# A change to a kernel

A Trainium2 kernel in Tile. Each change is traced through the code before it is run; then its result is given, and at the end why.

## The inputs

From the reference program:

~~~python
D_MODEL = 2048
BATCH = 1
SEQ = 256
DEPTH = 1
HEAD_DIM = 128
A_HEADS = 4
MOBA_BLOCK = 256
MOBA_TOPK = 3
MOBA_Q_CHUNK = 64
B_HEADS = 4
FOX_Q_BLOCK = 128
CONV_CH = 512
CONV_WIDTH = 31
D_Q_HEADS = 8
D_KV_HEADS = 2
D_HEAD_DIM = 64
WINDOW = 128
N_BUCKETS = 32
MAX_DISTANCE = 1024
N_BIAS_HEADS = A_HEADS + D_Q_HEADS
N_BRANCHES = 4
D_FF = -(-8 * D_MODEL // (3 * 256)) * 256
RMS_EPS = 1e-6
LN_EPS = 1e-5
A_W = A_HEADS * HEAD_DIM
B_W = B_HEADS * HEAD_DIM
D_QW = D_Q_HEADS * D_HEAD_DIM
D_KVW = D_KV_HEADS * D_HEAD_DIM
IN_SPLITS = (A_W, A_W, A_W, B_W, B_W, B_W, B_HEADS, 2 * CONV_CH, D_QW, D_KVW, D_KVW, N_BRANCHES * D_MODEL)
IN_OFFSETS = tuple(int(v) for v in np.cumsum(IN_SPLITS)[:-1])
IN_W = int(sum(IN_SPLITS))
kernel_name = 'hybrid_gated_moba_fox_conformer_swa'
_drawn_inputs = setup_inputs
def setup_inputs(seed: int = 0) -> dict:
    key = jax.random.key(seed)
    ks = jax.random.split(key, 24)
    d = D_MODEL
    return {
        'x': _normal(ks[0], (BATCH, SEQ, d), 1.0),
        'c': _normal(ks[1], (BATCH, d), 1.0),
        'rel_bias': _normal(ks[2], (N_BUCKETS, N_BIAS_HEADS), 0.5),
        'w_mod': _normal(ks[3], (DEPTH, d, 6 * d), 0.5 * d ** -0.5),
        'b_mod': _normal(ks[4], (DEPTH, 6 * d), 0.02),
        'mix_norm_pre': 1.0 + _normal(ks[5], (DEPTH, d), 0.05),
        'mix_norm_post': 1.0 + _normal(ks[6], (DEPTH, d), 0.05),
        'w_in': _normal(ks[7], (DEPTH, d, IN_W), d ** -0.5),
        'fox_bias': jax.random.uniform(ks[8], (DEPTH, B_HEADS), jnp.float32, minval=1.0, maxval=4.0),
        'conv_w': _normal(ks[9], (DEPTH, CONV_WIDTH, CONV_CH), CONV_WIDTH ** -0.5),
        'conv_b': _normal(ks[10], (DEPTH, CONV_CH), 0.02),
        'conv_ln_g': 1.0 + _normal(ks[11], (DEPTH, CONV_CH), 0.05),
        'conv_ln_b': _normal(ks[12], (DEPTH, CONV_CH), 0.02),
        'sinks': _normal(ks[13], (DEPTH, D_Q_HEADS), 1.0),
        'w_branch_a': _normal(ks[14], (DEPTH, A_W, d), A_W ** -0.5),
        'w_branch_b': _normal(ks[15], (DEPTH, B_W, d), B_W ** -0.5),
        'w_branch_c': _normal(ks[16], (DEPTH, CONV_CH, d), CONV_CH ** -0.5),
        'w_branch_d': _normal(ks[17], (DEPTH, D_QW, d), D_QW ** -0.5),
        'w_out': _normal(ks[18], (DEPTH, d, d), d ** -0.5),
        'ffn_norm_pre': 1.0 + _normal(ks[19], (DEPTH, d), 0.05),
        'ffn_norm_post': 1.0 + _normal(ks[20], (DEPTH, d), 0.05),
        'w_ffn_gate': _normal(ks[21], (DEPTH, d, D_FF), d ** -0.5),
        'w_ffn_up': _normal(ks[22], (DEPTH, d, D_FF), d ** -0.5),
        'w_ffn_down': _normal(ks[23], (DEPTH, D_FF, d), D_FF ** -0.5),
    }
def setup_inputs(seed=0):
    import zlib
    import numpy as np
    out = dict(_drawn_inputs(seed))
    spreads = {}
    factors = {'mix_norm_pre': 3.018,
     'mix_norm_post': 3.629,
     'conv_b': 7.81,
     'conv_ln_g': 5.115,
     'conv_ln_b': 27.658,
     'sinks': 22.089,
     'ffn_norm_pre': 2.962,
     'ffn_norm_post': 4.12}
    for name, (base, spread) in spreads.items():
        noise = np.random.default_rng([zlib.crc32(name.encode()), seed]).standard_normal(out[name].shape)
        drawn = base * np.exp(spread * noise) if base else spread * noise
        out[name] = __import__('jax').numpy.asarray(drawn.astype(out[name].dtype))
    for name, factor in factors.items():
        out[name] = (out[name] * factor).astype(out[name].dtype)
    return out
~~~

## The kernel

This version passes the check below.

~~~python
from contextlib import ExitStack
import numpy as np
import concourse.bass as bass
import concourse.bacc as bacc
import concourse.tile as tile
from concourse import mybir
from concourse.bass_utils import run_bass_kernel_spmd
F32 = mybir.dt.float32
F32R = mybir.dt.float32r
AF = mybir.ActivationFunctionType
ALU = mybir.AluOpType
PSUM = bass.MemoryType.PSUM
DRAM = bass.MemoryType.DRAM
P = 128
T = 256
D = 2048
KD = D // P
FF = 5632
KF = FF // P
NF = FF // 512
RMS_EPS = 1e-6
LN_EPS = 1e-5
TAPS = 31
NEG = -3.0e38
NRAW = 4
NSPLIT = 5
NSLOT = 30
STAGES = ((0, 2), (2, 4), (4, 6), (6, 10), (10, 16))
EARLY_GATES = 4
LAG = 2
LEAD = 2
HOP = 3
MLEAD = 1
MAXBG = 2
BUDGET = 1.0
CUT = 0
F_FIRST = 4
F_EARLY = 14
POOL_BACK = 28
POOL_EVERY = 2
ORDER = (2, 0, 1, 3)
PROJ = ("cg", "ca", "dkv", "aq", "ak", "av", "bq", "bk", "bv", "dq")
def _tiles(w):
    k, n = w.shape
    return np.ascontiguousarray(w.reshape(k // P, P, n // 512, 512).transpose(2, 1, 0, 3))
def _cols(v):
    return np.ascontiguousarray(v.reshape(-1, P).T)
def layout(i):
    w_in = np.asarray(i["w_in"])[0]
    off = np.cumsum([0, 512, 512, 512, 512, 512, 512, 4, 1024, 512, 128, 128])
    aq, ak, av, bq, bk, bv, bf, cu, dq, dk, dv, gl = off.tolist()
    hp = np.concatenate([np.concatenate([np.arange(64) + 64 * c, np.arange(64) + 64 * (c + 4)]) for c in range(4)])
    a = {}
    starts = {"cg": cu + 512, "ca": cu, "aq": aq, "ak": ak, "av": av, "bq": bq, "bk": bk, "bv": bv}
    mats = []
    for n in PROJ:
        if n == "dkv":
            continue
        cols = dq + hp if n == "dq" else np.arange(starts[n], starts[n] + 512)
        mats.append(w_in[:, cols])
    for b in ORDER:
        for j in range(4):
            s = gl + 2048 * b + 512 * j
            mats.append(w_in[:, s:s + 512])
    a["w_in"] = np.ascontiguousarray(np.stack(mats).reshape(25, KD, P, 512).transpose(0, 2, 1, 3))
    kv = np.concatenate([np.arange(dk, dk + 128), np.arange(dv, dv + 128), np.arange(bf, bf + 4)])
    a["w_kv"] = np.ascontiguousarray(w_in[:, kv].reshape(KD, P, 260).transpose(1, 0, 2))
    br = [np.asarray(i["w_branch_" + n])[0] for n in "abc"] + [np.asarray(i["w_branch_d"])[0][hp]]
    a["w_br"] = np.stack([_tiles(w) for w in br])
    a["w_out"] = _tiles(np.asarray(i["w_out"])[0])
    a["w_gate"] = _tiles(np.asarray(i["w_ffn_gate"])[0])
    a["w_up"] = _tiles(np.asarray(i["w_ffn_up"])[0])
    a["w_down"] = _tiles(np.asarray(i["w_ffn_down"])[0])
    a["w_mod"] = np.ascontiguousarray(np.asarray(i["w_mod"])[0].T).reshape(96, P, 1, D)
    a["x"] = np.ascontiguousarray(np.asarray(i["x"])[0])
    a["c"] = np.ascontiguousarray(np.asarray(i["c"]).reshape(1, D))
    names = ("b_mod", "mix_norm_pre", "ffn_norm_pre", "mix_norm_post", "ffn_norm_post", "conv_b", "conv_ln_g", "conv_ln_b")
    cols = [_cols(np.asarray(i[n])[0]) for n in names]
    cols.append(np.asarray(i["conv_w"])[0].reshape(TAPS, 4, P).transpose(2, 1, 0).reshape(P, 4 * TAPS))
    a["cols"] = np.ascontiguousarray(np.concatenate(cols, axis=1))
    a["sinks"] = np.ascontiguousarray(np.asarray(i["sinks"])).reshape(1, 8)
    a["fox_b"] = np.ascontiguousarray(np.asarray(i["fox_bias"])).reshape(1, 4)
    a["rel_bias"] = np.ascontiguousarray(np.asarray(i["rel_bias"]))
    f = np.float32
    a["k_ident"] = np.eye(P, dtype=f)
    a["k_tri"] = np.triu(np.ones((P, P), f))
    a["k_sel"] = np.repeat(np.eye(4, dtype=f)[:, :, None], T, axis=2).reshape(4, 1024)
    dist = 255 - np.arange(384)
    limits = np.array([16, 21, 27, 35, 46, 59, 77, 99, 128, 166, 216])
    dd = np.maximum(dist, 0)
    bucket = np.where(dd < 16, dd, 15 + (dd[:, None] >= limits).sum(1))
    hot = np.zeros((32, 384), f)
    hot[bucket, np.arange(384)] = 1.0
    mask = np.zeros((13, 384), f)
    mask[:, dist < 0] = NEG
    mask[4:12, dist >= 128] = NEG
    a["k_hot"] = hot
    a["k_mask"] = mask
    return a
class Kernel:
    def __init__(self, ctx, tc, a, out):
        self.tc, self.nc, self.a, self.out = tc, tc.nc, a, out
        pool = lambda name, bufs, **k: ctx.enter_context(tc.tile_pool(name=name, bufs=bufs, **k))
        self.const = pool("const", 1)
        self.rawp = pool("rawp", NRAW)
        self.splitp = pool("splitp", NSPLIT)
        self.slotp = pool("slotp", NSLOT)
        self.hrp = pool("hrp", 2)
        self.statp = pool("statp", 15)
        self.accp = pool("accp", 2, space=PSUM)
        self.smallp = pool("smallp", 4, space=PSUM)
        self.dramp = pool("dramp", 1, space=DRAM)
        self.count = 0
        self.units, self.subs = [], []
        self.ahead, self.nxt = 0, 0
        self.bg, self.queue = [], []
        ctx.enter_context(tc.manual_schedule())
    def name(self, s):
        self.count += 1
        return f"{s}_{self.count}"
    def slot(self, dt=F32):
        return self.slotp.tile([P, 1024], dt, name=self.name("slot"), tag="slot")
    def small(self):
        return self.smallp.tile([P, 512], F32, name=self.name("ps"), tag="ps")
    def stat(self, n):
        return self.statp.tile([P, n], F32, name=self.name("st"), tag="st")
    def fixed(self, n, dt=F32):
        return self.const.tile([P, n], dt, name=self.name("cst"))
    def const_in(self, key, eng=None):
        src = self.a[key]
        t = self.const.tile(list(src.shape), F32, name="in_" + key)
        (eng or self.nc.gpsimd).dma_start(t, src)
        return t
    def row_in(self, dst, src, n):
        self.nc.gpsimd.dma_start(dst, bass.AP(tensor=src.tensor, offset=src.offset, ap=[[0, P], [1, n]]))
    def unit(self, ap, nk, n):
        self.units.append({"ap": ap, "n": nk * n, "subs": 0})
        return len(self.units) - 1
    def gemm(self, w, k0, k1, n, lhs, post, tail=0, head=0, spare=0):
        state = {}
        subs = []
        for ka in range(k0, k1, 4):
            kb = min(ka + 4, k1)
            u = self.unit(w[:, ka:kb], kb - ka, n)
            for k in range(ka, kb, 2):
                self.units[u]["subs"] += 1
                subs.append({"kind": "w", "u": u, "off": (k - ka) * n, "n": n, "k": k, "ts": (0, 1), "spare": False})
        self.subs += subs
        last = len(subs) - 1
        groups = [subs[:head]] if head else []
        groups += [[x] for x in subs[head:len(subs) - tail]]
        groups += [subs[-tail:]] if tail else []
        for x in subs[:spare]:
            x["spare"] = True
        for g in groups:
            g[0]["events"] = ev = []
            order = [(0, 1)] if len(g) == 1 else [(0,), (1,)]
            for ts in order:
                for x in g:
                    ev.append(self.event(x, ts, state, k0, k1, n, lhs, post, x is subs[-1]))
    def event(self, s, ts, state, k0, k1, n, lhs, post, last):
        def run():
            self.gemm_pe(s, ts, state, k0, k1, n, lhs)
            if last:
                post(state["acc"], ts)
            if 1 in ts:
                s["wh"] = s["wl"] = None
                self.ahead -= not s["spare"]
        return run
    def gemm_pe(self, s, ts, state, k0, k1, n, lhs):
        nc = self.nc
        k = s["k"]
        if k == k0 and 0 in ts:
            state["acc"] = self.accp.tile([P, 2, 512], F32, name=self.name("acc"), tag="acc")
        acc = state["acc"]
        wh = s["wh"].rearrange("p (k n) -> p k n", k=2)
        wl = s["wl"].rearrange("p (k n) -> p k n", k=2)
        for i in range(2):
            xh, xl = lhs(k + i)
            for t in ts:
                for m, (x, w) in enumerate(((xh, wh), (xh, wl), (xl, wh))):
                    nc.tensor.matmul(acc[:, t, :n], lhsT=x[:, t * P:(t + 1) * P], rhs=w[:, i, :],
                                     start=(k + i == k0 and m == 0), stop=(k + i == k1 - 1 and m == 2))
    def mod(self, idx, tail, first=False):
        u = self.unit(self.a["w_mod"][idx], 1, D)
        self.units[u]["subs"] = 1
        self.subs.append({"kind": "m", "u": u, "idx": idx, "tail": tail, "first": first})
    def load(self, u):
        if u < len(self.units):
            d = self.units[u]
            raw = self.rawp.tile([P, 2048], F32, name=self.name("raw"), tag="raw")
            src = d["ap"].rearrange("p k n -> p (k n)")
            self.nc.sync.dma_start(raw[:, :d["n"]], src)
            d["raw"], d["left"] = raw, d["subs"]
    def split(self, q):
        if q >= len(self.subs):
            return
        nc, s = self.nc, self.subs[q]
        d = self.units[s["u"]]
        raw = d["raw"]
        if s["kind"] == "m":
            nc.vector.tensor_tensor_reduce(raw, raw, self.c_act, scale=1.0, scalar=0.0, op0=ALU.mult, op1=ALU.add,
                                           accum_out=self.mcol[:, s["idx"]:s["idx"] + 1])
            if s["first"]:
                for _ in range(2):
                    self.nxt += 1
                    self.split(self.nxt)
            if s["tail"]:
                s["tail"]()
        else:
            n = 2 * s["n"]
            if s["spare"]:
                wh, wl = self.slot(F32R), self.slot(F32R)
            else:
                wh = self.splitp.tile([P, 1024], F32R, name=self.name("wh"), tag="wh")
                wl = self.splitp.tile([P, 1024], F32R, name=self.name("wl"), tag="wl")
                self.ahead += 1
            r = raw[:, s["off"]:s["off"] + n]
            nc.scalar.activation(wh[:, :n], r, AF.Copy)
            eng = nc.gpsimd if s.get("pool") else nc.vector
            eng.tensor_tensor(wl[:, :n], r, wh[:, :n].bitcast(F32), op=ALU.subtract)
            s["wh"], s["wl"] = wh[:, :n], wl[:, :n]
        d["left"] -= 1
        if d["left"] == 0:
            self.load(s["u"] + NRAW)
    def first_loads(self):
        for u in range(1, NRAW):
            self.load(u)
    def drive(self):
        for q, s in enumerate(self.subs):
            if s["kind"] == "m":
                self.fill()
                continue
            for ev in s.get("events", ()):
                self.fill()
                self.step()
                ev()
            if "post" in s:
                s["post"]()
        while self.bg or self.queue:
            self.step()
    def fill(self):
        while self.nxt < len(self.subs):
            s = self.subs[self.nxt]
            if s["kind"] == "w" and not s["spare"] and self.ahead >= NSPLIT:
                return
            self.split(self.nxt)
            self.nxt += 1
    def spawn(self, g, wait=0):
        self.bg.append([g, wait])
    def step(self):
        spent = 0.0
        while self.queue and sum(len(i) > 2 for i in self.bg) < MAXBG:
            self.bg.append([self.queue.pop(0), 0, True])
        for item in list(self.bg):
            if item[1] > 0:
                item[1] -= 1
                continue
            if spent >= BUDGET:
                continue
            try:
                item[1], cost = next(item[0])
                item[1] -= 1
                spent += cost
            except StopIteration:
                self.bg.remove(item)
    def hilo(self, hi, lo, src, scale=None):
        nc = self.nc
        if scale is None:
            nc.scalar.activation(hi, src, AF.Copy)
            nc.vector.tensor_tensor(lo, src, hi.bitcast(F32), op=ALU.subtract)
        else:
            nc.scalar.activation(hi, src, AF.Copy, scale=scale)
            nc.vector.scalar_tensor_tensor(lo, src, scale, hi.bitcast(F32), op0=ALU.mult, op1=ALU.subtract)
    def rstd(self, sums, width, eps):
        nc = self.nc
        n = sums.shape[-1]
        r = self.stat(1)
        if n > 1:
            nc.vector.reduce_sum(r, sums, axis=mybir.AxisListType.X)
        else:
            nc.vector.tensor_copy(r, sums)
        nc.vector.tensor_scalar(r, r, 1.0 / width, eps, op0=ALU.mult, op1=ALU.add)
        nc.scalar.activation(r, r, AF.Sqrt)
        o = self.stat(1)
        nc.vector.reciprocal(o, r)
        return o
    def setup(self):
        nc = self.nc
        row = self.slot()
        rows = [row, self.slot()]
        for h in range(2):
            nc.sync.dma_start(rows[h][0:1], self.a["c"][:, h * 1024:(h + 1) * 1024])
        self.load(0)
        self.x = {}
        for t in range(2):
            for h in range(2):
                s = self.slot()
                nc.sync.dma_start(s, self.a["x"][t * P:(t + 1) * P, h * 1024:(h + 1) * 1024])
                self.x[t, h] = s
        self.ident = self.const_in("k_ident", nc.scalar)
        cols = self.const_in("cols", nc.scalar)
        at = 0
        for n, w in (("b_mod", 96), ("norm_m", KD), ("norm_f", KD), ("post_m", KD), ("post_f", KD),
                     ("conv_b", 4), ("conv_ln_g", 4), ("conv_ln_b", 4), ("conv_w", 4 * TAPS)):
            setattr(self, n, cols[:, at:at + w])
            at += w
        for n in ("m", "f"):
            setattr(self, "A_" + n, self.fixed(KD))
            setattr(self, "B_" + n, self.fixed(KD))
        self.mcol = self.fixed(96)
        self.ones = self.fixed(P)
        nc.vector.memset(self.ones, 1.0)
        self.c_act = self.fixed(D)
        for h in range(4):
            ps = self.small()
            nc.tensor.matmul(ps, lhsT=self.ones[0:1, :], rhs=rows[h // 2][0:1, (h % 2) * 512:(h % 2) * 512 + 512],
                             start=True, stop=True)
            nc.scalar.activation(self.c_act[:, h * 512:(h + 1) * 512], ps, AF.Silu)
    def setup_late(self):
        nc = self.nc
        self.sinks = self.fixed(8)
        self.row_in(self.sinks, self.a["sinks"], 8)
        self.fox_b = self.fixed(4)
        self.row_in(self.fox_b, self.a["fox_b"], 4)
        self.ln_eps = self.fixed(1)
        nc.vector.memset(self.ln_eps, LN_EPS)
        tab = self.slot()
        nc.vector.memset(tab[:32, :13], 0.0)
        nc.gpsimd.dma_start(tab[:32, :12], self.a["rel_bias"])
        nc.gpsimd.dma_start(tab[:32, 512:896], self.a["k_hot"])
        mask = self.slot()
        nc.gpsimd.dma_start(mask[:13, :384], self.a["k_mask"])
        yield 8, 0.0
        ps = self.small()
        nc.tensor.matmul(ps[:13, :384], lhsT=tab[:32, :13], rhs=tab[:32, 512:896], start=True, stop=True)
        yield 1, 0.0
        nc.vector.tensor_tensor(mask[:13, 512:896], ps[:13, :384], mask[:13, :384], op=ALU.add)
        self.rvec = self.dramp.tile([13, 384], F32, name="rvec")
        nc.gpsimd.dma_start(self.rvec, mask[:13, 512:896])
    def bias_tile(self, h0, n):
        s = self.slot()
        v = s[:, :n * 256].rearrange("p (h k) -> p h k", h=n)
        r = self.rvec[:, :]
        self.nc.gpsimd.dma_start(v, bass.AP(tensor=r.tensor, offset=r.offset + h0 * 384, ap=[[1, P], [384, n], [1, 256]]))
        return v
    def sumsq(self, srcs):
        n = len(srcs)
        st = self.stat(n)
        for i, s in enumerate(srcs):
            junk = self.small()
            w = s.shape[-1]
            self.nc.scalar.activation(junk[:, :w], s, AF.Square, accum_out=st[:, i:i + 1])
        return st
    def x_to_xnT(self):
        nc = self.nc
        self.split(self.nxt)
        self.nxt += 1
        xn, self.xnT = {}, [self.slot().rearrange("p (c t) -> p c t", c=4) for _ in range(4)]
        for t in range(2):
            st = self.sumsq([self.x[t, h][:, s * 512:(s + 1) * 512] for h in range(2) for s in range(2)])
            r = self.rstd(st, D, RMS_EPS)
            for h in range(2):
                nc.vector.tensor_scalar(self.x[t, h], self.x[t, h], r, None, op0=ALU.mult)
        for p in range(8):
            ps = self.small().rearrange("p (c t) -> p c t", c=2)
            for c in range(2):
                k = 2 * p + c
                for t in range(2):
                    nc.tensor.transpose(ps[:, c, t * P:(t + 1) * P],
                                        self.x[t, k // 8][:, (k % 8) * P:(k % 8 + 1) * P], self.ident)
            nc.scalar.activation(self.xnT[p // 2][:, (p % 2) * 2:(p % 2) * 2 + 2], ps, AF.Copy)
        self.x = {}
    def mod_chunk(self, n, k):
        nc = self.nc
        sh, sc = (k, KD + k) if n == "m" else (3 * KD + k, 4 * KD + k)
        A, B = getattr(self, "A_" + n)[:, k:k + 1], getattr(self, "B_" + n)[:, k:k + 1]
        v = self.stat(1)
        nc.vector.tensor_scalar(v, self.mcol[:, sc:sc + 1], self.b_mod[:, sc:sc + 1], 1.0, op0=ALU.add, op1=ALU.add)
        nc.vector.tensor_tensor(A, v, getattr(self, "norm_" + n)[:, k:k + 1], op=ALU.mult)
        nc.vector.tensor_tensor(B, self.mcol[:, sh:sh + 1], self.b_mod[:, sh:sh + 1], op=ALU.add)
        if n == "f":
            return
        if k % 4 == 0:
            self.hT.append(tuple(self.slot(F32R).rearrange("p (c t) -> p c t", c=4) for _ in range(2)))
        if k % 2 == 0:
            self.hraw = self.hrp.tile([P, 2, T], F32, name=self.name("hr"), tag="hr")
        nc.vector.tensor_scalar(self.hraw[:, k % 2], self.xnT[k // 4][:, k % 4], A, B, op0=ALU.mult, op1=ALU.add)
        if k % 2:
            hi, lo = self.hT[k // 4]
            o = k % 4 - 1
            self.hilo(hi[:, o:o + 2], lo[:, o:o + 2], self.hraw)
        if k % 4 == 3:
            self.xnT[k // 4] = None
    def lhs_h(self, k):
        hi, lo = self.hT[k // 4]
        return hi[:, k % 4], lo[:, k % 4]
    def proj_post(self, name, n, first, last):
        def post(acc, ts):
            nc = self.nc
            v = acc[:, :, :n]
            if first:
                self.part[name] = self.slot()[:, :2 * n].rearrange("p (t n) -> p t n", t=2)
                if last and name[0] == "g":
                    nc.scalar.activation(self.part[name], v, AF.Tanh, scale=0.5)
                else:
                    nc.scalar.activation(self.part[name], v, AF.Copy)
            else:
                tmp = self.slot()[:, :2 * n].rearrange("p (t n) -> p t n", t=2)
                nc.scalar.activation(tmp, v, AF.Copy)
                nc.gpsimd.tensor_tensor(self.part[name], self.part[name], tmp, op=ALU.add)
                if last and name[0] == "g":
                    nc.scalar.activation(self.part[name], self.part[name], AF.Tanh, scale=0.5)
            if last:
                self.done_proj(name)
        return post
    def done_proj(self, name):
        self.ready.add(name)
        for key, need, fn in self.waiting[:]:
            if need <= self.ready:
                self.waiting.remove((key, need, fn))
                self.queue.append(fn())
    def conv(self):
        nc = self.nc
        g, a = self.part.pop("cg"), self.part.pop("ca")
        nc.scalar.activation(g, g, AF.Tanh, scale=0.5)
        yield 1, 0.0
        for t in range(2):
            nc.vector.scalar_tensor_tensor(a[:, t], g[:, t], 1.0, a[:, t], op0=ALU.add, op1=ALU.mult)
        g = None
        pads = [self.slot()[:, :572].rearrange("p (c t) -> p c t", c=2) for _ in range(2)]
        for h in pads:
            nc.vector.memset(h[:, :, 0:30], 0.0)
        yield HOP, 1.2
        for i in range(2):
            ps = self.small().rearrange("p (c t) -> p c t", c=2)
            for c in range(2):
                for t in range(2):
                    k = 2 * i + c
                    nc.tensor.transpose(ps[:, c, t * P:(t + 1) * P], a[:, t, k * P:(k + 1) * P], self.ident)
            yield 1, 0.0
            nc.scalar.activation(pads[i][:, :, 30:286], ps, AF.Copy, scale=0.5)
        a = None
        yield 1, 0.0
        out = self.slot().rearrange("p (c t) -> p c t", c=4)
        n = 0
        for j in range(TAPS):
            for c in range(4):
                src = pads[c // 2][:, c % 2, j:j + T]
                w = self.conv_w[:, c * TAPS + j:c * TAPS + j + 1]
                if j == 0:
                    nc.vector.tensor_scalar(out[:, c], src, w, self.conv_b[:, c:c + 1], op0=ALU.mult, op1=ALU.add)
                else:
                    nc.vector.scalar_tensor_tensor(out[:, c], src, w, out[:, c], op0=ALU.mult, op1=ALU.add)
                n += 1
                if n % 4 == 0:
                    yield 1, 1.6
        pads = None
        yield HOP, 0.1
        ps = self.small()
        for c in range(4):
            nc.tensor.matmul(ps[:, :T], lhsT=self.ones, rhs=out[:, c], start=(c == 0), stop=(c == 3))
        yield 1, 0.0
        sq = self.slot().rearrange("p (c t) -> p c t", c=4)
        for c in range(4):
            nc.vector.scalar_tensor_tensor(out[:, c], ps[:, :T], -1.0 / 512, out[:, c], op0=ALU.mult, op1=ALU.add)
            nc.scalar.activation(sq[:, c], out[:, c], AF.Square)
            if c == 1:
                yield 1, 0.7
        yield HOP, 0.7
        ps = self.small()
        for c in range(4):
            nc.tensor.matmul(ps[:, :T], lhsT=self.ones, rhs=sq[:, c], start=(c == 0), stop=(c == 3))
        yield 1, 0.0
        r = sq[:, 0]
        nc.scalar.activation(r, ps[:, :T], AF.Sqrt, scale=1.0 / 512, bias=self.ln_eps)
        nc.vector.reciprocal(sq[:, 1], r)
        yield 1, 0.4
        for c in range(4):
            nc.vector.tensor_tensor(out[:, c], out[:, c], sq[:, 1], op=ALU.mult)
            nc.scalar.activation(out[:, c], out[:, c], AF.Silu, scale=self.conv_ln_g[:, c:c + 1],
                                 bias=self.conv_ln_b[:, c:c + 1])
            if c % 2:
                yield 1, 0.7
        hi, lo = (self.slot(F32R).rearrange("p (c t) -> p c t", c=4) for _ in range(2))
        for c in range(0, 4, 2):
            self.hilo(hi[:, c:c + 2], lo[:, c:c + 2], out[:, c:c + 2])
            yield HOP, 0.6
        self.branch[2] = (hi, lo)
    def flip(self, v):
        step, size = v.ap[-1]
        return bass.AP(tensor=v.tensor, offset=v.offset + (size - 1) * step, ap=list(v.ap)[:-1] + [[-step, size]])
    def feature_major(self, src, n, scale, flip=False):
        nc = self.nc
        dst = self.slot()[:, :n * T].rearrange("p (c t) -> p c t", c=n)
        for c0 in range(0, n, 2):
            m = min(2, n - c0)
            ps = self.small()[:, :m * T].rearrange("p (c t) -> p c t", c=m)
            for c in range(m):
                for t in range(2):
                    nc.tensor.transpose(ps[:, c, t * P:(t + 1) * P], src[:, t, (c0 + c) * P:(c0 + c + 1) * P], self.ident)
            yield 1, 0.0
            if flip:
                nc.scalar.activation(dst[:, c0:c0 + m].rearrange("p c (t q) -> p (c t) q", t=2),
                                     self.flip(ps.rearrange("p c (t q) -> p (c t) q", t=2)), AF.Copy, scale=scale)
            else:
                nc.scalar.activation(dst[:, c0:c0 + m], ps, AF.Copy, scale=scale)
        yield HOP, 0.0
        return dst
    def softmax_probs(self, heads, logits, bias, sink):
        nc = self.nc
        res = {}
        for t in (1, 0):
            L = 256 if t else 128
            pr = self.slot()[:, :4 * L].rearrange("p (h k) -> p h k", h=4)
            mx, sm = self.stat(4), self.stat(4)
            per = 2 if t else 4
            for h0 in range(0, 4, per):
                ps = self.small()[:, :per * L].rearrange("p (h k) -> p h k", h=per)
                for h in range(per):
                    logits(ps[:, h], h0 + h, t, L)
                yield 1, 0.0
                for h in range(per):
                    b = bias(h0 + h)
                    nc.vector.tensor_tensor_reduce(pr[:, h0 + h], ps[:, h], b[:, 256 - L:], scale=1.0, scalar=NEG,
                                                   op0=ALU.add, op1=ALU.max, accum_out=mx[:, h0 + h:h0 + h + 1])
                    if h % 2:
                        yield 1, 0.7
            nm = self.stat(4)
            if sink is not None:
                nc.vector.tensor_tensor(mx, mx, sink, op=ALU.max)
                es = self.stat(4)
                nc.vector.tensor_tensor(es, sink, mx, op=ALU.subtract)
            nc.vector.tensor_scalar(nm, mx, -1.0, None, op0=ALU.mult)
            for h in range(4):
                nc.scalar.activation(pr[:, h], pr[:, h], AF.Exp, bias=nm[:, h:h + 1], accum_out=sm[:, h:h + 1])
            if sink is not None:
                nc.scalar.activation(es, es, AF.Exp)
            yield 1, 0.1
            if sink is not None:
                nc.vector.tensor_tensor(sm, sm, es, op=ALU.add)
            rs = self.stat(4)
            nc.vector.reciprocal(rs, sm)
            for h in range(4):
                nc.vector.tensor_scalar(pr[:, h], pr[:, h], rs[:, h:h + 1], None, op0=ALU.mult)
            yield 1, 0.9
            res[t] = pr
        yield HOP, 0.0
        pt0 = self.slot().rearrange("p (h q) -> p h q", h=4)
        pt1 = self.slot()[:, :512].rearrange("p (h q) -> p h q", h=4)
        for h0 in (0, 2):
            ps = self.small().rearrange("p (h q) -> p h q", h=2)
            for h in range(2):
                nc.tensor.transpose(ps[:, h, :P], res[0][:, h0 + h, :], self.ident)
                nc.tensor.transpose(ps[:, h, P:], res[1][:, h0 + h, :P], self.ident)
            yield 1, 0.0
            nc.scalar.activation(pt0[:, h0:h0 + 2].rearrange("p h (t q) -> p (h t) q", t=2),
                                 self.flip(ps.rearrange("p h (t q) -> p (h t) q", t=2)), AF.Copy)
        ps = self.small().rearrange("p (h q) -> p h q", h=4)
        for h in range(4):
            nc.tensor.transpose(ps[:, h], res[1][:, h, P:], self.ident)
        yield 1, 0.0
        nc.scalar.activation(pt1, self.flip(ps), AF.Copy)
        yield HOP, 0.0
        return pt0, pt1
    def values(self, ps, h, vsrc, c0, n, pt, b):
        nc = self.nc
        pt0, pt1 = pt
        v = lambda s: vsrc[:, s, c0:c0 + n]
        nc.tensor.matmul(ps[b:b + n, :P], lhsT=v(0), rhs=pt0[:, h, :P], start=True, stop=True)
        nc.tensor.matmul(ps[b:b + n, P:], lhsT=v(0), rhs=pt0[:, h, P:], start=True, stop=False)
        nc.tensor.matmul(ps[b:b + n, P:], lhsT=v(1), rhs=pt1[:, h], start=False, stop=True)
    def branch_out(self, i, emit):
        hi, lo = (self.slot(F32R).rearrange("p (c t) -> p c t", c=4) for _ in range(2))
        for c0 in (0, 2):
            ps = self.small().rearrange("p (c t) -> p c t", c=2)
            for c in range(2):
                emit(ps[:, c], c0 + c)
            yield 1, 0.0
            self.hilo(hi[:, c0:c0 + 2], lo[:, c0:c0 + 2], ps)
            yield 1, 0.6
        yield HOP, 0.0
        self.branch[i] = (hi, lo)
    def attn_a(self):
        nc = self.nc
        bias = self.bias_tile(0, 4)
        qT = yield from self.feature_major(self.part.pop("aq"), 4, P ** -0.5, True)
        kT = yield from self.feature_major(self.part.pop("ak"), 4, 1.0)
        def logits(ps, h, t, L):
            nc.tensor.matmul(ps, lhsT=qT[:, h, t * P:(t + 1) * P], rhs=kT[:, h, :L], start=True, stop=True)
        pt = yield from self.softmax_probs(4, logits, lambda h: bias[:, h], None)
        v = self.part.pop("av")
        yield from self.branch_out(0, lambda ps, h: self.values(ps, h, v, h * P, P, pt, 0))
    def attn_b(self):
        nc = self.nc
        kv = self.part["dkv"]
        z = self.stat(8).rearrange("p (t h) -> p t h", t=2)
        u = self.stat(8).rearrange("p (t h) -> p t h", t=2)
        w = self.stat(8).rearrange("p (t h) -> p t h", t=2)
        for t in range(2):
            nc.vector.tensor_tensor(z[:, t], kv[:, t, 256:260], self.fox_b, op=ALU.add)
        nc.vector.tensor_scalar(u, z, -1.0, None, op0=ALU.mult)
        nc.vector.tensor_tensor(u, u, z, op=ALU.max)
        nc.scalar.activation(u, u, AF.Exp, scale=-1.0)
        nc.scalar.activation(w, u, AF.Ln, bias=1.0)
        nc.vector.tensor_scalar(z, z, 0.0, None, op0=ALU.min)
        nc.vector.tensor_tensor(z, z, w, op=ALU.subtract)
        cs = self.slot()
        ss = self.slot()
        sel = ss[:4].rearrange("p (h t) -> p h t", h=4)
        nc.gpsimd.dma_start(ss[:4], self.a["k_sel"])
        tri = cs[:, 512:512 + P]
        nc.gpsimd.dma_start(tri, self.a["k_tri"])
        bias = self.bias_tile(12, 1)
        yield HOP, 0.8
        ps = self.small()
        nc.tensor.matmul(ps[:4, :P], lhsT=z[:, 0], rhs=tri, start=True, stop=True)
        nc.tensor.matmul(ps[:4, P:T], lhsT=z[:, 0], rhs=self.ones, start=True, stop=False)
        nc.tensor.matmul(ps[:4, P:T], lhsT=z[:, 1], rhs=tri, start=False, stop=True)
        yield 1, 0.0
        cum, neg = cs[:4, :T], cs[:4, T:2 * T]
        nc.scalar.activation(cum.rearrange("p (t q) -> p t q", t=2),
                             self.flip(ps[:4, :T].rearrange("p (t q) -> p t q", t=2)), AF.Copy)
        nc.scalar.activation(neg, ps[:4, :T], AF.Copy, scale=-1.0)
        qT = yield from self.feature_major(self.part.pop("bq"), 4, P ** -0.5, True)
        kT = yield from self.feature_major(self.part.pop("bk"), 4, 1.0)
        def logits(ps, h, t, L):
            nc.tensor.matmul(ps, lhsT=qT[:, h, t * P:(t + 1) * P], rhs=kT[:, h, :L], start=True, stop=False)
            nc.tensor.matmul(ps, lhsT=sel[:, h, :P], rhs=neg[:, :L], start=False, stop=False)
            nc.tensor.matmul(ps, lhsT=cum[:, t * P:(t + 1) * P], rhs=sel[:, h, :L], start=False, stop=True)
        pt = yield from self.softmax_probs(4, logits, lambda h: bias[:, 0], None)
        v = self.part.pop("bv")
        yield from self.branch_out(1, lambda ps, h: self.values(ps, h, v, h * P, P, pt, 0))
    def attn_d(self):
        nc = self.nc
        kv = self.part.pop("dkv")
        qT = yield from self.feature_major(self.part.pop("dq"), 4, 64 ** -0.5, True)
        kT = yield from self.feature_major(kv, 1, 1.0)
        pts = []
        for g in range(2):
            bias = self.bias_tile(4 + 4 * g, 4)
            yield 1, 0.0
            def logits(ps, h, t, L):
                nc.tensor.matmul(ps, lhsT=qT[64 * g:64 * g + 64, h, t * P:(t + 1) * P],
                                 rhs=kT[64 * g:64 * g + 64, 0, :L], start=True, stop=True)
            pt = yield from self.softmax_probs(4, logits, lambda h: bias[:, h], self.sinks[:, 4 * g:4 * g + 4])
            pts.append(pt)
        def emit(ps, c):
            for g in range(2):
                self.values(ps, c, kv, P + 64 * g, 64, pts[g], 64 * g)
        yield from self.branch_out(3, emit)
    def y_post(self, j, n, i):
        def post(acc, ts):
            nc = self.nc
            g = self.part.pop(f"g{j}{i}")
            if n == 0:
                self.y[j] = self.slot().rearrange("p (t n) -> p t n", t=2)
                for t in range(2):
                    nc.vector.scalar_tensor_tensor(self.y[j][:, t], g[:, t], 1.0, acc[:, t], op0=ALU.add, op1=ALU.mult)
                return
            for t in range(2):
                nc.vector.scalar_tensor_tensor(g[:, t], g[:, t], 1.0, acc[:, t], op0=ALU.add, op1=ALU.mult)
            for t in range(2):
                nc.vector.tensor_tensor(self.y[j][:, t], self.y[j][:, t], g[:, t], op=ALU.add)
            if n == 3:
                self.spawn(self.to_lhs(self.y.pop(j), self.yT, 0.5), LEAD)
        return post
    def to_lhs(self, src, dst, scale):
        nc = self.nc
        hi, lo = (self.slot(F32R).rearrange("p (c t) -> p c t", c=4) for _ in range(2))
        dst.append((hi, lo))
        for c0 in (0, 2):
            ps = self.small().rearrange("p (c t) -> p c t", c=2)
            for c in range(2):
                for t in range(2):
                    nc.tensor.transpose(ps[:, c, t * P:(t + 1) * P], src[:, t, (c0 + c) * P:(c0 + c + 1) * P], self.ident)
            yield 1, 0.0
            self.hilo(hi[:, c0:c0 + 2], lo[:, c0:c0 + 2], ps, scale)
            yield 1, 0.6
    def gt_tail(self, n, k):
        nc = self.nc
        idx = (2 if n == "m" else 5) * KD + k
        v = self.stat(1)
        nc.vector.tensor_scalar(v, self.mcol[:, idx:idx + 1], self.b_mod[:, idx:idx + 1],
                                getattr(self, "post_" + n)[:, k:k + 1], op0=ALU.add, op1=ALU.mult)
        if k % 4 == 0:
            self.diag = self.hrp.tile([P, 4, P], F32, name=self.name("hr"), tag="hr")
        nc.vector.tensor_scalar(self.diag[:, k % 4], self.ident, v, None, op0=ALU.mult)
        if k % 8 == 0:
            self.gg[n].append(self.slot())
        if k % 4 == 3:
            self.spawn(self.gt_rows(self.gg[n][k // 8][:, (k % 8 - 3) * P:(k % 8 + 1) * P], self.diag), 5)
    def gt_rows(self, dst, diag):
        nc = self.nc
        ps = self.small()
        for i in range(4):
            nc.tensor.matmul(ps[:, i * P:(i + 1) * P], lhsT=self.ones, rhs=diag[:, i], start=True, stop=True)
        yield 1, 0.0
        nc.scalar.activation(dst, ps, AF.Copy)
    def norm_post(self, n, j):
        def post(acc, ts):
            nc = self.nc
            if j == 0:
                self.zs = [self.statp.tile([P, 4], F32, name=self.name("zs"), tag="zs") for _ in range(2)]
                self.zg = {}
                self.dummy = self.stat(1)
                nc.scalar.activation(self.dummy, self.ones[:, 0:1], AF.Sqrt)
            for t in ts:
                if j % 2 == 0:
                    self.zg[t, j // 2] = self.slot()
                junk = self.small()
                nc.scalar.activation(junk, acc[:, t], AF.Square, accum_out=self.zs[t][:, j:j + 1])
                nc.vector.tensor_tensor(self.zg[t, j // 2][:, (j % 2) * 512:(j % 2) * 512 + 512], acc[:, t],
                                        self.gg[n][j // 2][:, (j % 2) * 512:(j % 2) * 512 + 512], op=ALU.mult)
            if j == 3:
                if 1 in ts:
                    self.gg[n] = []
                for t in ts:
                    if n == "m":
                        self.residual_m(t)
                    else:
                        self.residual_f(t)
        return post
    def prefetch_x(self):
        self.xr = {}
        for t in range(2):
            for h in range(2):
                s = self.slot()
                self.nc.gpsimd.dma_start(s, self.a["x"][t * P:(t + 1) * P, h * 1024:(h + 1) * 1024])
                self.xr[t, h] = s
    def residual_m(self, t):
        nc = self.nc
        if t == 0:
            self.x2 = self.dramp.tile([T, D], F32, name="x2")
            self.xn = {}
        else:
            self.yT = []
            self.hT = [tuple(self.slot(F32R).rearrange("p (c t) -> p c t", c=4) for _ in range(2)) for _ in range(4)]
            self.hT_half(0, 0)
            self.hT_half(0, 1)
        r = self.rstd(self.zs[t], D, RMS_EPS)
        st = self.stat(2)
        for h in range(2):
            z, x = self.zg.pop((t, h)), self.xr[t, h]
            nc.vector.scalar_tensor_tensor(x, z, r, x, op0=ALU.mult, op1=ALU.add)
            nc.scalar.activation(z, x, AF.Square, accum_out=st[:, h:h + 1])
            self.xn[t, h] = z
        r2 = self.rstd(st, D, RMS_EPS)
        for h in range(2):
            nc.vector.tensor_scalar(self.xn[t, h], self.xr[t, h], r2, None, op0=ALU.mult)
            nc.gpsimd.dma_start(self.x2[t * P:(t + 1) * P, h * 1024:(h + 1) * 1024], self.xr.pop((t, h)))
    def hT_half(self, t, h):
        nc = self.nc
        for c in (2 * h, 2 * h + 1):
            ps = self.small().rearrange("p (c t) -> p c t", c=4)
            raw = self.hrp.tile([P, 4, P], F32, name=self.name("hr"), tag="hr")
            for i in range(4):
                k = 4 * c + i
                nc.tensor.transpose(ps[:, i], self.xn[t, h][:, (k % 8) * P:(k % 8 + 1) * P], self.ident)
            for i in range(4):
                k = 4 * c + i
                nc.vector.tensor_scalar(raw[:, i], ps[:, i], self.A_f[:, k:k + 1], self.B_f[:, k:k + 1],
                                        op0=ALU.mult, op1=ALU.add)
            hi, lo = self.hT[c]
            self.hilo(hi[:, :, t * P:(t + 1) * P], lo[:, :, t * P:(t + 1) * P], raw)
        self.xn.pop((t, h))
    def residual_f(self, t):
        nc = self.nc
        if t:
            self.uT = []
        r = self.rstd(self.zs[t], D, RMS_EPS)
        for h in range(2):
            z, x = self.zg.pop((t, h)), self.xr.pop((t, h))
            for q in range(2):
                v = slice(q * 512, q * 512 + 512)
                nc.vector.scalar_tensor_tensor(x[:, v], z[:, v], r, x[:, v], op0=ALU.mult, op1=ALU.add)
                nc.sync.dma_start(self.out[t * P:(t + 1) * P, h * 1024 + q * 512:h * 1024 + q * 512 + 512], x[:, v])
    def prefetch_x2(self):
        self.xr = {}
        for t in range(2):
            for h in range(2):
                s = self.slot()
                self.nc.gpsimd.dma_start(s, self.x2[t * P:(t + 1) * P, h * 1024:(h + 1) * 1024])
                self.xr[t, h] = s
    def ffn_gate_post(self, f):
        def post(acc, ts):
            self.silu = self.slot().rearrange("p (t n) -> p t n", t=2)
            self.nc.scalar.activation(self.silu, acc, AF.Silu)
        return post
    def ffn_up_post(self, f):
        def post(acc, ts):
            u, self.silu = self.silu, None
            for t in range(2):
                self.nc.vector.tensor_tensor(u[:, t], u[:, t], acc[:, t], op=ALU.mult)
            if f == NF - 1:
                self.hT = []
            self.spawn(self.to_lhs(u, self.uT, None), LEAD)
        return post
    def lhs_f(self, k):
        if k == 0:
            self.first_k += 1
            if self.first_k == 2:
                self.hT_half(1, 0)
                self.hT_half(1, 1)
        return self.lhs_h(k)
    def lhs_of(self, attr):
        def lhs(k):
            hi, lo = getattr(self, attr)[k // 4]
            return hi[:, k % 4], lo[:, k % 4]
        return lhs
    def plan(self):
        a = self.a
        self.hT, self.part, self.ready = [], {}, set()
        self.first_k = 0
        self.branch, self.y, self.yT, self.uT = {}, {}, [], []
        self.gg = {"m": [], "f": []}
        self.waiting = [("c", {"cg", "ca"}, self.conv), ("a", {"aq", "ak", "av"}, self.attn_a),
                        ("b", {"bq", "bk", "bv", "dkv"}, self.attn_b),
                        ("d", {"dq", "dkv", "bv"}, self.attn_d)]
        widx = {}
        for n in PROJ:
            if n != "dkv":
                widx[n] = len(widx)
        names = list(PROJ)
        gates = [f"g{j}{b}" for b in ORDER for j in range(4)]
        for n in gates:
            widx[n] = len(widx)
        def w_tile(n, k0, k1, first, last):
            width = 260 if n == "dkv" else 512
            w = a["w_kv"] if n == "dkv" else a["w_in"][widx[n]]
            self.gemm(w, k0, k1, width, self.lhs_h, self.proj_post(n, width, first, last))
        def m_chunk(n, k, first=False):
            sh, sc = (k, KD + k) if n == "m" else (3 * KD + k, 4 * KD + k)
            self.mod(sc, None)
            self.mod(sh, lambda: self.mod_chunk(n, k), first)
        def gt(n, k):
            self.mod((2 if n == "m" else 5) * KD + k, lambda: self.gt_tail(n, k))
        def mix(ws, ms, lead=0):
            groups_w, groups_m = [], []
            for lst, fns in ((groups_w, ws), (groups_m, ms)):
                for fn in fns:
                    n0, u0 = len(self.subs), len(self.units)
                    fn()
                    by = {}
                    for s in self.subs[n0:]:
                        by.setdefault(s["u"], []).append(s)
                    lst += [(self.units[u], by[u]) for u in sorted(by)]
                    del self.subs[n0:]
                    del self.units[u0:]
            W, M = max(len(groups_w) - lead, 1), len(groups_m)
            mi = 0
            for wi in range(len(groups_w)):
                self.place(groups_w[wi])
                while mi < M and mi * W < (wi + 1) * M:
                    self.place(groups_m[mi])
                    mi += 1
            while mi < M:
                self.place(groups_m[mi])
                mi += 1
        group = names + gates[:EARLY_GATES]
        for k in range(*STAGES[0]):
            m_chunk("m", k, k == STAGES[0][1] - 1)
        for si, (k0, k1) in enumerate(STAGES):
            nxt = STAGES[si + 1] if si + 1 < len(STAGES) else (0, 0)
            ws = [lambda n=n: w_tile(n, k0, k1, k0 == 0, k1 == KD) for n in group]
            ms = [lambda k=k: m_chunk("m", k) for k in range(*nxt)]
            if not ms:
                ms = [lambda k=k: m_chunk("f", k) for k in range(F_FIRST)]
            mix(ws, ms, MLEAD)
        pool0 = len(self.subs) - POOL_BACK
        def full(n):
            return lambda: w_tile(n, 0, KD, True, True)
        def y_tile(n, j):
            def lhs(k):
                i = ORDER[n]
                while i not in self.branch:
                    self.step()
                hi, lo = self.branch[i]
                return hi[:, k], lo[:, k]
            return lambda: self.gemm(a["w_br"][ORDER[n], j], 0, 4, 512, lhs, self.y_post(j, n, ORDER[n]))
        seq = [full(n) for n in gates[EARLY_GATES:]]
        for n in range(3):
            for j in range(4):
                seq.insert(min(LAG + 8 * n + 2 * j, len(seq)), y_tile(n, j))
        mix(seq[:CUT], [])
        mix(seq[CUT:], [lambda k=k: m_chunk("f", k) for k in range(F_FIRST, F_EARLY)] + [lambda k=k: gt("m", k) for k in range(KD)])
        mix([y_tile(3, j) for j in range(4)], [])
        lhs_y = self.lhs_of("yT")
        def out_tile(n):
            self.gemm(a["w_out"][n], 0, KD, 512, lhs_y, self.norm_post("m", n), tail=4 * (n == 3))
            if n == 1:
                self.subs[-1]["post"] = self.prefetch_x
        mix([lambda n=n: out_tile(n) for n in range(4)], [lambda k=k: m_chunk("f", k) for k in range(F_EARLY, KD)], 5)
        self.pool_range(pool0, len(self.subs))
        def ffn(f):
            self.gemm(a["w_gate"][f], 0, KD, 512, self.lhs_f if f == 0 else self.lhs_h, self.ffn_gate_post(f),
                      head=4 * (f == 0), spare=4 * (f == 0))
            self.gemm(a["w_up"][f], 0, KD, 512, self.lhs_h, self.ffn_up_post(f))
        ffn(0)
        mix([lambda f=f: ffn(f) for f in range(1, 8)], [lambda k=k: gt("f", k) for k in range(KD)])
        for f in range(8, NF):
            ffn(f)
        lhs_u = self.lhs_of("uT")
        def down(n):
            self.gemm(a["w_down"][n], 0, KF, 512, lhs_u, self.norm_post("f", n), tail=4 * (n == 3))
        for n in range(4):
            down(n)
        self.subs[-12]["post"] = self.prefetch_x2
    def pool_range(self, a, b):
        w = [s for s in self.subs[a:b] if s["kind"] == "w"]
        for s in w[::POOL_EVERY]:
            s["pool"] = True
    def place(self, g):
        u, subs = g
        self.units.append(u)
        for s in subs:
            s["u"] = len(self.units) - 1
            self.subs.append(s)
def build(tc, a, out):
    with ExitStack() as ctx:
        k = Kernel(ctx, tc, a, out)
        k.plan()
        k.setup()
        k.first_loads()
        k.x_to_xnT()
        k.spawn(k.setup_late(), 4)
        k.drive()
def kernel(**inputs):
    arrays = layout(inputs)
    nc = bacc.Bacc("TRN2", target_bir_lowering=False, num_devices=1)
    feeds, a = {}, {}
    for n, v in arrays.items():
        feeds[f"in_{n}_dram"] = v
        a[n] = nc.dram_tensor(f"in_{n}_dram", v.shape, mybir.dt.from_np(v.dtype), kind="ExternalInput").ap()
    out = nc.dram_tensor("out_0_dram", (T, D), F32, kind="ExternalOutput").ap()
    with tile.TileContext(nc) as tc:
        build(tc, a, out)
    r = run_bass_kernel_spmd(nc, [feeds], core_ids=[0])
    return r.results[0]["out_0_dram"].reshape(1, T, D)
~~~

## The check

Each version is built for the chip and then run in the instruction-level simulator with its race detector on. The run must end, and the outputs must be finite and agree with the reference within bounds. A version can fail by a data race, a semaphore race, a deadlock, NaN or inf, wrong values, a read of memory that it has not written, or a refusal by the build. The simulator fills memory that was never written with NaN and refuses most reads of bytes that still belong to an earlier tile. Tile gives a tile its slot at its first write; tiles of one tag take their slots in the order in which the code first writes them, while other ready work may be reordered; a deadlock over slots is found when the kernel is built.

## Change 1, to the kernel above

~~~diff
--- before.py
+++ after.py
@@ -26,7 +26,7 @@
 NSPLIT = 5
 NSLOT = 30
 STAGES = ((0, 2), (2, 4), (4, 6), (6, 10), (10, 16))
-EARLY_GATES = 4
+EARLY_GATES = 6
 LAG = 2
 LEAD = 2
 HOP = 3
~~~

### Trace

1. The diff has one hunk: `EARLY_GATES = 4` becomes 6. In `plan` it alters `group = names + gates[:EARLY_GATES]` and `seq = [full(n) for n in gates[EARLY_GATES:]]`. The buffers touched are the `part` tiles of tag "slot" (30 buffers of 4 KiB), and the order of gemms on tag "acc". No semaphore, shape or DRAM address is edited.

2. Are names and weights still matched? `gates` is g02, g12, g22, g32, g00, g10, g20, and so on, and `widx` is filled for all 16 whatever the constant. The early gates gain g00 and g10. `proj_post` applies the Tanh under `last and name[0] == "g"` in both arms, so a staged gate ends with the same function. Values close.

3. Is each gate written before its `part.pop`? With ten full gates the inserts at 2+8n+2j give g20, g30, Y00, g01, Y01, g11, Y02, g21, Y03, g31, Y10, g03, Y11, g13, Y12, g23, Y13, g33, Y20, Y21, Y22, Y23. Y10 pops g00 (early), Y12 pops g20, Y20 pops g01. Every pop follows its write. Branches are guarded by `while i not in self.branch: self.step()`.

4. Does the pool hold the longer lives? Each early gate owns a slot from stage 0. In the last stage, hT holds 8, the projections 10 and the gates 6: 24, plus one `tmp`. During the conv taps, cg and ca give way to two pads and `out`: 8+8+6+3+1 = 26. This closes below 30.

5. Stage 4 has 16 tiles of 3 events, 48 steps. `conv` is queued after event 6, takes taps at steps 14 to 44, and ends at 63. `attn_a` is starved by cost 1.6 until 45, and `attn_b` starts at 64. Gemms then run: g20 at 49–56, g30 at 57–64, Y00 at 65–66, g01 at 67–74, Y01 at 75–76.

6. Step 64, counting only tiles with a later access: hT 8, dkv, av, bq, bk, bv, dq 6, gates 8, probabilities 2, conv branch 2, and cs, ss, bias of b 3: 29. The y tile of Y00 makes 30 for a moment. It fits.

7. Step 76: `branch_out` of a writes `hi` and `lo`. Live before: hT 8, dkv, av, bv, dq 4, gates 8, y 1, conv branch 2, cs, ss, bias 3, qT and kT of b 2, pt0 and pt1 2: 30. Two more make 32. With four early gates the same step has five gates and two y tiles, so 28 plus 2, exactly 30. The old constant therefore sits on the limit here.

8. Can the overflow drain? ACT stops on `hi`. The next values matmuls, at step 77, release pt0, pt1 and av. They need only PE, a second "ps" buffer and weight splits that `fill` queued earlier. If the build lets PE run past the stopped ACT write, this place drains; in strict code order it does not.

9. It recurs. At step 95 pt1 of b is tile 31: hT 8, dkv and bv 2, gates 8, y 3, branches 4, pt 2, d's qT, kT, bias, probabilities 4. Only Y03's matmuls, which follow, release the conv branch. At step 115 the second group of d writes its probabilities as tile 31, on DVE, ahead of the y_post that would release g10. There the first release is qT and kT at the t=0 logits of step 120, while ps buffers from 114, 116, a `gt_rows` and 120 fill all four of tag "ps", and only five weight splits are ahead. That is a very thin margin.

10. Would a larger pool be hidden somewhere? Slots take 120 KiB, raw 32, splits 40, hrp 4, and constants about 11, so SBUF is nearly full; NSLOT stays 30 and no space refusal arises.

11. Races and stale reads: Tile makes the waits from accesses, and the reordered gemms add no raw alias. A short pool stalls a first write and does not hand out live bytes.

12. Weighing: values and names close, while live slots exceed 30 in code order at several places that the old constant met at 30 or below. Each has a narrow escape by PE running ahead, and step 115 is the least comfortable. A deadlock over tag "slot" at build is the likelier forecast; if it passes, step 120's logits closing step 115 is the line that saves it.

Verdict before the run: it deadlocks (chance of passing: 31 in 100).

### Result

The version passed the check.

## Why change 1 passed

A near version deadlocked:

~~~text
DeadlockException: Deadlock detected!
Tile slot_897_4429 (needed by I-4516, InstActivation from kernel.py::563) is waiting for a slot of tag 'slot' of pool 'slotp' (bufs=30); all of that tag's slots are held by slot_125_488, slot_152_601, slot_157_622, slot_162_643, slot_167_664, slot_172_677, slot_173_678, slot_303_1235, slot_304_1236, slot_403_1694, slot_404_1695, slot_50_221, slot_51_222, slot_725_3528, slot_726_3529, slot_735_3592, slot_776_3801, slot_790_3862, slot_815_3992, slot_816_3993, slot_826_4064, slot_837_4115, slot_855_4206, slot_874_4328, slot_878_4340, slot_87_337, slot_886_4383, slot_896_4428, slot_899_4435, slot_ [cut]
[cut]
~~~

From that version to this one:

~~~diff
--- before.py
+++ after.py
@@ -27,5 +27,5 @@
 NSLOT = 30
 STAGES = ((0, 2), (2, 4), (4, 6), (6, 10), (10, 16))
-EARLY_GATES = 7
+EARLY_GATES = 6
 LAG = 2
 LEAD = 2
~~~

The place that the message reports is the write `nc.scalar.activation(pt1, self.flip(ps), AF.Copy)` in `softmax_probs`, here run for `attn_b`, near step 95 by the trace's count, where it asks for a 31st slot. ACT stalls there, and the build succeeds if PE can reach a release first. In this version Y03's two events fall at 95 and 96. They are the last reads of the conv branch's `hi` and `lo`, and their weights are already split (`NSPLIT = 5`). The first matmul that reads `pt1` comes after `yield HOP`, at 98. The release therefore precedes the dependent read on PE.

With seven early gates, stage 4 has 51 events, and g31 sits at 90 to 97 with Y03 at 98 and 99. `drive` calls `self.step()` before `ev()`, so b's `values` matmuls precede Y03 on PE. They wait for `pt1`, which waits for a slot that Y03 would release.

The message fits. `slot_897` is wanted by an activation while its neighbour `slot_896` is held, as for `pt1` and `pt0`. Four consecutive pairs fit hT; 725/726 and 815/816 fit the conv and a branches. The message also names line 563, which in the printed code is the `pt1` write. The held `slot_899` fits the `bias_tile` that `attn_d` takes in the same step in which `attn_b` creates `pt0`, `pt1` and one "ps" tile (896, 897, 898). The step numbers are counted from the code, as the message gives none. The rule comes from the message and the code: a slot's release must not sit behind its waiter's reader.

On a chip. No chip run of this version is shown, and a pass in the simulator leaves that open.

The trace in hindsight. Step 9 reached the right place, "at step 95 pt1 of b is tile 31", and the right release, Y03's matmuls. It did not ask whether b's `values` come before or after Y03 on PE. `yield HOP` puts them at 98, after events 95 and 96, which closes the place firmly. One more early gate would have reversed the order.

The step then moved to 115 and called it "a very thin margin" without settling it; the pass shows that it drains, or that its count is high. Step 12 turned several open margins into a forecast of a deadlock, although steps 8 and 9 had named a release for each, and it assumed that the overflow in code order was enough. Step 8's escape, the matmuls that release `pt0`, `pt1` and `av`, holds in the code. Step 12's "the old constant met at 30 or below" was computed at step 76 only. No other false step is shown by the run.

To carry over. When a change lengthens slot lives under a manual schedule, a count above the pool size is only a question: list, in each engine's order, whether the releasing read comes before the write that waits for the slot, where both are on one engine, and before the first read of the tile that waits, and whether anything that the releasing read itself needs, such as a weight split or a "ps" buffer, is queued behind that write.
